# A change to a kernel

A Trainium2 kernel in Tile. Each change is traced through the code before it is run; then its result is given, and at the end why.

## The inputs

From the reference program:

~~~python
D_MODEL = 1024
BATCH = 1
SEQ = 1024
DEPTH = 1
ATT_HEADS = 8
ATT_KV_HEADS = 2
ATT_HEAD_DIM = 64
ATT_GROUP = ATT_HEADS // ATT_KV_HEADS
WINDOW = 128
ATT_BLOCK = 128
RET_HEADS = 4
RET_KEY_DIM = 128
RET_VAL_DIM = 256
RET_CHUNK = 128
D_FF = -(-8 * D_MODEL // (3 * 256)) * 256
EPS = 1e-6
ATT_Q_W = ATT_HEADS * ATT_HEAD_DIM
ATT_KV_W = ATT_KV_HEADS * ATT_HEAD_DIM
RET_QK_W = RET_HEADS * RET_KEY_DIM
RET_V_W = RET_HEADS * RET_VAL_DIM
IN_WIDTHS = (ATT_Q_W, ATT_KV_W, ATT_KV_W, RET_QK_W, RET_QK_W, RET_V_W, RET_V_W, D_MODEL, D_MODEL)
D_IN = sum(IN_WIDTHS)
HEAD_DIM = 64
D_MIX = D_MODEL
D_ATTN = D_MIX // 2
D_SGU = D_MIX - D_ATTN
N_ATTN_HEADS = D_ATTN // HEAD_DIM
N_SGU_GROUPS = D_SGU // HEAD_DIM
SGU_GROUP_DIM = D_SGU // N_SGU_GROUPS
D_IN_PROJ = 3 * D_ATTN + 2 * D_SGU
DILATED_BRANCHES = ((128, 1), (512, 4), (2048, 16))
SGU_CHUNK = 128
D_FF_2 = 4 * D_MODEL
N_REL_BUCKETS = 32
REL_MAX_DISTANCE = 1024
RMS_EPS = 1e-6
LN_EPS = 1e-5
NEG_INF = -1e30
def setup_inputs(seed=0):
    out = dict(first_inputs(seed))
    for name, value in second_inputs(seed + 1).items():
        if name != "x":
            out[name + "_2"] = value
    return out
def setup_inputs(seed=0):
    import zlib
    import numpy as np
    out = dict(_drawn_inputs(seed))
    spreads = {}
    factors = {'norm_mix': 2.763,
     'att_sinks': 28.688,
     'ret_gn_gain': 6.773,
     'norm_ffn': 3.451,
     'sgu_ln_b_2': 5.431}
    for name, (base, spread) in spreads.items():
        noise = np.random.default_rng([zlib.crc32(name.encode()), seed]).standard_normal(out[name].shape)
        drawn = base * np.exp(spread * noise) if base else spread * noise
        out[name] = __import__('jax').numpy.asarray(drawn.astype(out[name].dtype))
    for name, factor in factors.items():
        out[name] = (out[name] * factor).astype(out[name].dtype)
    return out
~~~

## The kernel

This version passes the check below. Parts that the changes do not touch are left out, as marked.

~~~python
from collections import deque
from contextlib import ExitStack
import numpy as np
import concourse.bass as bass
import concourse.tile as tile
from concourse import mybir
from concourse._compat import with_exitstack
F32 = mybir.dt.float32
F32R = mybir.dt.float32r
AF = mybir.ActivationFunctionType
ALU = mybir.AluOpType
PSUM = bass.MemoryType.PSUM
DRAM = bass.MemoryType.DRAM
P = 128
D = 1024
SEQ = 1024
NT = SEQ // P
DFF = 2816
DFF2 = 4096
EPS = 1e-6
LN_EPS = 1e-5
BIG = 3.0e38
# ... lines 23 to 30 stand in the diff
L_BIAS = L_CLS + L_BAND
def _constants():
    c = {}
    ident = np.eye(P, dtype=np.float32)
    j = np.arange(P)[:, None].astype(np.float64)
    i = np.arange(P)[None, :].astype(np.float64)
    dect, dq = [], []
    for h in range(4):
        lg = RET_LOG_G[h]
        dect.append(np.where(i >= j, np.exp(-lg * (j + 1.0)), 0.0) * 128.0 ** -0.5)
# ... lines 41 to 48 left out
    c["c_alibi"] = np.concatenate(
        [np.where(ok, -8.0 * slopes[h] * dist, -8.0e30) for h in range(8)], axis=1
    ).astype(np.float32)
    def bucket(rel):
# ... lines 53 to 56 left out
        return np.where(rel > 0, 16, 0) + np.where(n < 8, n, large)
# ... lines 58 to 73 left out
class Act:
    def __init__(self, k, name, nkt):
        self.k, self.name, self.nkt = k, name, nkt
        self.t = {}
        self.missing = set()
    def expect(self, tiles):
        self.missing |= set(tiles)
    def ensure(self, tiles):
        while self.missing & set(tiles):
            self.k.pump()
    def pair(self, kp, half):
        if (kp, half) not in self.t:
            self.t[(kp, half)] = (
                self.k.S(f"{self.name}h{kp}_{half}", [P, 2, 512], F32R),
                self.k.S(f"{self.name}l{kp}_{half}", [P, 2, 512], F32R),
            )
        return self.t[(kp, half)]
    def half(self, kt, half):
        self.ensure(range(4 * half, 4 * half + 4))
        h, l = self.t[(kt // 2, half)]
        return h[:, kt % 2, :], l[:, kt % 2, :]
    def tok(self, kt, t):
        self.ensure([t])
# ... lines 97 to 105 stand in the diff
        self.tc, self.nc, self.a = tc, tc.nc, a
        self.cp = ctx.enter_context(tc.tile_pool(name="cp", bufs=1))
        self.sp = ctx.enter_context(tc.tile_pool(name="sp", bufs=self.NS))
        self.rp = ctx.enter_context(tc.tile_pool(name="rp", bufs=2))
        self.hp = ctx.enter_context(tc.tile_pool(name="hp", bufs=6))
        self.mp = ctx.enter_context(tc.tile_pool(name="mp", bufs=24))
        self.pm = ctx.enter_context(tc.tile_pool(name="pm", bufs=4, space=PSUM))
        self.pt = ctx.enter_context(tc.tile_pool(name="pt", bufs=3, space=PSUM))
        self.pv = ctx.enter_context(tc.tile_pool(name="pv", bufs=1, space=PSUM))
        self.dp = ctx.enter_context(tc.tile_pool(name="dp", bufs=1, space=DRAM))
        self.n = 0
        self.pend, self.act = deque(), []
        self.chunks, self.pieces = [], []
        self.raw, self.raw_next, self.raw_live = {}, 0, 0
        self.n_split, self.n_used = 0, 0
        self.ready = {}
        self.ahead = 1
        self.mid_pump = True
        self.oldest, self.most = False, 99
        self.late, self.open = [], set()
        self.new = 1
        self.low = self.nc.vector
    def nm(self, s):
        self.n += 1
        return f"{s}_{self.n}"
    def S(self, name, shape=(P, 1024), dt=F32):
        return self.sp.tile(list(shape), dt, tag="s", name=self.nm(name))
    def H(self, name, shape=(P, 512), dt=F32):
        return self.hp.tile(list(shape), dt, tag="h", name=self.nm(name))
    def M(self, name, n):
        return self.mp.tile([P, 8], F32, tag="m", name=self.nm(name))[:, :n]
    def PM(self, name):
        return self.pm.tile([P, 512], F32, tag="mm", name=self.nm(name))
    def PS(self, name):
        return self.PM(name)
    def PT(self, name):
        return self.pt.tile([P, 4, P], F32, tag="tp", name=self.nm(name))
    def PV(self, name):
        return self.pv.tile([P, 512], F32, tag="pv", name=self.nm(name))
    def pump(self, new=None):
        old = list(self.act)
        if self.oldest:
            for g in old:
                self._step(g)
            old = []
        for _ in range(self.new if new is None else new):
            if not self.pend or len(self.act) >= self.most:
                break
            g = self.pend.popleft()
            self.act.append(g)
            self._step(g)
        for g in reversed(old):
            self._step(g)
# ... lines 159 to 169 left out
    def add_piece(self, key, ck, shape, src):
        def emit(r):
            hi = self.S("wh", shape, F32R)
            lo = self.S("wl", shape, F32R)
# ... lines 174 to 180 left out
    def split(self, hi, lo, s, late=False):
        self.nc.scalar.copy(hi, s)
        def rest():
            e.tensor_tensor(lo, s, hi.bitcast(F32), ALU.subtract)
        e = self.low
        if late:
            self.late.append(rest)
        else:
            rest()
    def flush(self, n=None):
        n = len(self.late) if n is None else n
        ops, self.late = self.late[:n], self.late[n:]
        for op in ops:
            op()
# ... lines 195 to 197 left out
            r = self.rp.tile([P, 2048], F32, tag="raw", name=self.nm("raw"))
# ... lines 199 to 203 left out
    def split_next(self):
        key, ck, emit = self.pieces[self.n_split]
# ... lines 206 to 219 left out
    def tick(self):
        n = len(self.late)
        for _ in range(2):
            if self.n_split < len(self.pieces) and self.n_split - self.n_used < self.ahead:
                self.split_next()
        self.flush(n)
    def get(self, key):
        while key not in self.ready:
            self.flush()
            self.split_next()
        if key in self.open:
            self.flush()
        self.n_used += 1
        return self.ready.pop(key)
# ... lines 234 to 239 left out
        for u, key in enumerate(keys):
# ... lines 241 to 243 left out
    def t2_chunk(self, wa, ca, wb, cb, keys):
        def load(s):
            return lambda r: r.rearrange("p (k s c) -> p k s c", k=8, s=2)[:, :, s, :]
        va = wa[:, ca : ca + P].rearrange("(k p) c -> p k c", p=P)
        vb = wb[:, cb : cb + P].rearrange("(k p) c -> p k c", p=P)
        ck = self.add_chunk([(load(0), va), (load(1), vb)])
        for u, key in enumerate(keys):
# ... lines 251 to 256 left out
        for u, key in enumerate(keys):
# ... lines 258 to 260 left out
    def s_chunks(self, specs):
# ... lines 262 to 280 left out
        for i in range(len(specs)):
            for n in ((2, 5, 1, 3, 6) if i == 0 else (1, 3, 6)):
                put(i, n)
            nxt = i + 1 < len(specs)
            if nxt:
                put(i + 1, 2)
            if nxt:
# ... lines 288 to 293 left out
    def s_emits(self, view, form):
# ... lines 295 to 298 left out
        def fin(src):
            t = self.S("ws", [P, 2, 4, P], F32R)
            self.split(form(t[:, 0]), form(t[:, 1]), src, late=True)
            return t[:, 0], t[:, 1]
        def comb(key, f):
            def e(r):
                tmp[key] = t = form(self.H("tc", [P, 4, P]))
# ... lines 306 to 308 left out
        sub = lambda o, x, y: nc.vector.tensor_tensor(o, x, y, ALU.subtract)
# ... lines 310 to 315 left out
            7: comb("t3", lambda r, t: sub(t, blk(r, 1, 1), blk(r, 0, 1))),
            4: comb("t4", lambda r, t: sub(t, blk(r, 1, 0), tmp["t2"])),
        }
    def d_chunks(self, w, k0, m, key, order):
        nc = self.nc
        view = lambda r: r[:, : 512 * m].rearrange("p (k c) -> p k c", k=m)
        apart = order.index(2) < order.index(6)
# ... lines 323 to 328 stand in the diff
        def piece(p, j):
            ks = slice(2 * j, min(2 * j + 2, m))
            n = ks.stop - ks.start
            def blk(kh, ch):
                if ck[kh, ch] not in self.raw:
                    self.flush()
                    self.load_raw(ck[kh, ch])
                return view(self.raw[ck[kh, ch]])[:, ks, :]
            def t1():
                tmp[j] = self.S("wt", [P, n, 512])
                sub(tmp[j], blk(0, 1), blk(0, 0))
            def emit(r):
                if apart and p == order[0] and j == 0:
                    for i in range(nj):
# ... lines 343 to 349 stand in the diff
                elif p == 3:
                    sub(blk(0, 1), blk(1, 1), blk(0, 1))
                src = (tmp[j] if p in (5, 6) or p == 4 and not apart else own[j] if p == 4 or p == 2 and apart
                       else view(r)[:, ks, :])
                hi = self.S("wh", [P, n, 512], F32R)
                lo = self.S("wl", [P, n, 512], F32R)
                self.split(hi, lo, src, late=True)
                if apart and p == 6:
                    def t4(t=tmp.pop(j)):
                        sub(own[j], own[j], t)
                    self.late.append(t4)
                elif not apart and p == 1:
                    t1()
                elif not apart and p == 2:
                    sub(tmp[j], src, tmp[j])
                if p == 4:
                    (own if apart else tmp).pop(j)
                return hi, lo
            self.add_emit(f"{key}:{p}_{j}", ck[at[p]] if p in at else None, emit)
        for p in order:
            for j in range(nj):
                piece(p, j)
    def upgrade(self, X, S):
        nc = self.nc
        add = lambda o, x, y: nc.vector.tensor_tensor(o, x, y, ALU.add)
        sub = lambda o, x, y: nc.vector.tensor_tensor(o, x, y, ALU.subtract)
        while X.missing:
            yield
        late = []
        def put(i, kp, t):
            hi, lo = self.S(f"S{i}h", [P, 2, 512], F32R), self.S(f"S{i}l", [P, 2, 512], F32R)
            nc.scalar.copy(hi, t)
            S.t[(i, kp)] = (hi, lo)
            late.append((lo, t, hi.bitcast(F32)))
        def rest():
            sub(*late.pop(0))
# ... lines 386 to 416 left out
        S.ready = True
    def s_group(self, ps, w, ops, first):
        nc = self.nc
        hi, lo = w
        for i, (xh, xl) in enumerate(ops):
# ... lines 422 to 424 left out
    def s_run(self, X, S, pairs, at={}):
# ... lines 426 to 428 left out
        A = lambda kh, th: [X.half(4 * kh + i, th) for i in range(4)]
# ... lines 430 to 494 left out
    def t_group(self, ps, w, X, half, kts, cs=0):
        nc = self.nc
        hi, lo = w
        n = len(kts)
        for i, kt in enumerate(kts):
            xh, xl = X.half(kt, half)
            wh, wl = hi[:, kt, cs : cs + P], lo[:, kt, cs : cs + P]
# ... lines 502 to 506 left out
    def t_unit(self, w, X, evac, kts=range(8)):
        for half in range(2):
# ... lines 509 to 513 left out
    def m_group(self, ps, X, t, ws, mid=None):
        nc = self.nc
        n = len(ws)
        for i, (kt, wh, wl) in enumerate(ws):
            xh, xl = X.tok(kt, t)
            nc.tensor.matmul(ps, xh, wh, start=(i == 0), stop=False)
            nc.tensor.matmul(ps, xh, wl, start=False, stop=False)
            nc.tensor.matmul(ps, xl, wh, start=False, stop=(i == n - 1))
            if n == 8 and i == 3 and self.mid_pump:
                self.pump()
                if mid is not None:
                    mid()
# ... lines 526 to 539 left out
    def to_feat(self, xn, X, t):
        X.missing.discard(t)
        self._to_feat(xn, X, t)
    def _to_feat(self, xn, X, t):
        nc = self.nc
        for q in range(2):
            tp = self.PT("tp")
            for s in range(4):
                kt = 4 * q + s
# ... lines 549 to 558 left out
    def norm_chain(self, xt, t, g_bc, X):
        nc = self.nc
        xn = self.S("xn")
        ssq = self.M("ssq", 1)
        nc.scalar.activation(xn, xt, AF.Square, accum_out=ssq)
        r = yield from self.rstd(ssq, 1, 1.0 / D, EPS)
        nc.vector.scalar_tensor_tensor(xn, xt, r, g_bc, op0=ALU.mult, op1=ALU.mult)
# ... lines 566 to 571 left out
    def plan(self):
        a = self.a
        w_in = a["w_in"][0]
        def m_full(w, c0, key):
            for c in range(2):
                self.m_chunk(w, 4 * c, 4, c0, 512, [f"{key}_{2 * c}", f"{key}_{2 * c + 1}"])
        for c in range(2):
            m_full(w_in, O_RV + 512 * c, f"rv{c}")
# ... lines 580 to 586 left out
        for c in range(2):
# ... lines 588 to 592 left out
            for u in range(2):
                def src(hi, lo, r, u=u):
                    return hi, lo, r.rearrange("p (k c) -> p k c", k=4)[:, :, u * 256 : u * 256 + 256]
                self.add_piece(f"ao{2 * c + u}", ck, [P, 4, 256], src)
        self.d_chunks(a["w_ret_o"][0], 0, 4, "ro", ORD_R)
        self.d_chunks(a["w_out"][0], 0, 4, "wo", ORD_O)
# ... lines 599 to 604 left out
        self.s_chunks(specs)
        self.dchunks = [(0, 3), (6, 4), (14, 4)]
        for k0, m in self.dchunks:
            self.d_chunks(a["w_down"][0], k0, m, f"d{k0}", ORD_D)
        w2 = a["w_in_2"][0]
        m_full(w2, 1024, "v")
        m_full(w2, 2048, "zv")
# ... lines 612 to 619 stand in the diff
        self.s_chunks(specs)
        self.echunks = [(8 * c, 4) for c in range(4)]
        for k0, m in self.echunks:
            self.d_chunks(a["w_ff2_2"][0], k0, m, f"e{k0}", ORD_E)
    def run(self):
        nc, a = self.nc, self.a
        self.plan()
        dp = self.dp
# ... lines 628 to 631 left out
        X = Act(self, "X", 8)
        X.expect(range(NT))
        xin = a["x"][0]
        g_mix = None
        for t in range(NT):
            xt = self.S("xt")
            nc.sync.dma_start(xt, xin[t * P : (t + 1) * P, :])
            if t == 0:
                g_mix = self.bcast("gmix", a["norm_mix"][0])
            self.pend.append(self.norm_chain(xt, t, g_mix, X))
# ... lines 642 to 644 left out
        for step in "100s01s010ss":
            if step == "s":
                self.split_next()
                self.flush()
            else:
                self.pump(int(step))
        rv_d = dp.tile([SEQ, 1024], F32, name="rv_d")
        for c in range(2):
            ws = [self.get(f"rv{c}_{s}") for s in range(4)]
            wl = [(kt, ws[kt // 2][0][:, kt % 2, :], ws[kt // 2][1][:, kt % 2, :]) for kt in range(8)]
            for t in range(NT):
                if c == 1 and t >= 7:
                    self.ahead = 3
# ... lines 658 to 662 left out
                vt = self.H("vt")
# ... lines 664 to 684 left out
        tp = self.PT("tp")
        nc.tensor.transpose(tp[:, 0, 0:8], self.gnr, self.ident[0:8, 0:8])
        nc.vector.tensor_scalar(self.gn2, tp[:, 0, 0:8], 0.5, None, op0=ALU.mult)
    def block1(self, X, XS):
        nc, a, dp = self.nc, self.a, self.dp
# ... lines 690 to 741 left out
        self.ahead = 4
# ... lines 743 to 747 left out
        self.ahead = 1
# ... lines 749 to 765 left out
        self.ret_chunks, self.ret_heads, rows = 32, 4, {}
# ... lines 767 to 787 left out
        self.mid_rows = rows
# ... lines 789 to 791 left out
        self.a_ok = lambda k0, p: self.ret_heads <= (2 if p == 1 else 0) if k0 == 0 else left[0] <= {1: 12, 2: 8}.get(p, 0)
# ... lines 793 to 799 left out
        for i in range(8):
# ... lines 801 to 803 left out
            for half in range(2):
                sl = slice(512 * half, 512 * half + 512)
# ... lines 806 to 819 left out
        self.ahead = WR
# ... lines 821 to 823 left out
        def gate_load():
            if finals:
                i, th = finals.popleft()
                t, sl = self.S("gm", [P, 2, 512]), slice(512 * th, 512 * th + 512)
# ... lines 828 to 830 left out
        def ro_evac(p, s, ps):
            th, ch = self.OUT[p]
# ... lines 833 to 852 left out
        for t in range(NT):
            xt = self.S("xt")
            nc.sync.dma_start(xt, xin[t * P : (t + 1) * P, :])
            res.append(xt)
        def wo_evac(p, s, ps):
            th, ch = self.OUT[p]
            t = 4 * th + s
            sl = res[t][:, 512 * ch : 512 * ch + 512]
# ... lines 861 to 864 left out
        self.ahead = WO
        self.d_run("wo", 8, 4, ORD_O, wo_evac)
        self.ffn1(X2, x1_d)
    def ffn1(self, X, x1_d):
        nc, a, dp = self.nc, self.a, self.dp
# ... lines 870 to 887 left out
        self.ahead = 3
        S = Act(self, "S", 0)
        self.pend.append(self.upgrade(X, S))
        for half in range(2):
# ... lines 892 to 897 left out
        def gate_ev(i):
            def ev(th, c, ps, add):
                t = self.S("sg", [P, 2, 512]) if (i + c, 1 - th) not in sg else sg[i + c, 1 - th][1]
                sl = t[:, th, :]
# ... lines 902 to 908 left out
        def up_ev(i):
            def ev(th, c, ps, add):
                sl, t = sg[i + c, th]
# ... lines 912 to 925 left out
        self.ahead = 3
# ... lines 927 to 935 left out
        x2_d = [dp.tile([P, 1024], F32, name=f"x2_d{t}") for t in range(NT)]
# ... lines 937 to 939 left out
        self.ahead, self.a_ahead = WD, AD
# ... lines 941 to 943 left out
        xn = {}
        def turn(t):
            while t not in xn:
                self.pump()
            self.to_feat(xn.pop(t), Z, t)
        for ci, (k0, m) in enumerate(self.dchunks):
# ... lines 950 to 953 left out
            def evac(p, s, ps):
                th, ch = self.OUT[p]
                t = 4 * th + s
                sl = res[t][:, 512 * ch : 512 * ch + 512]
                nc.vector.tensor_tensor(sl, ps, sl, ALU.add)
                if last:
                    if p == 6:
                        self.a_ahead = AL
                    if p in (2, 4):
                        self.pend.append(self.final_chain(res[t], t, gf, gm, x2_d[t], xn))
                    if p == 4 and s > 1:
                        turn(s - 2)
                elif p in (7, 4):
                    self.a_load()
            self.d_run(f"d{k0}", k0, m, ORD_D, evac)
        v_d = dp.tile([SEQ, 512], F32, name="v_d")
        self.oldest, self.most = True, 2
        self.ahead = 1
# ... lines 972 to 978 left out
        self.oldest, self.most = False, 99
        self.block2(Z, x2_d, v_d)
    def v_group(self, Z, t, wl, v_d, mid):
        nc = self.nc
        ps = self.PM("v")
        self.m_group(ps, Z, t, wl, mid)
        self.tick()
        vt = self.H("vt")
# ... lines 987 to 991 left out
    OUT = {1: (0, 0), 5: (1, 1), 6: (0, 1), 3: (0, 1), 7: (1, 1), 2: (0, 0), 4: (1, 0)}
    def d_queue(self, mid_d, chunks, orders):
        self.mid_d, self.mid_rows, self.a_ready = mid_d, {}, {}
        self.a_todo = deque((k0, m, p, j) for (k0, m), o in zip(chunks, orders) for p in o for j in range((m + 1) // 2))
        self.a_rows = deque(k0 + (i + m * (o[0] == 2)) % (2 * m) for (k0, m), o in zip(chunks, orders) for i in range(2 * m))
        self.a_tmp, self.a_done, self.a_used, self.a_ahead = {}, 0, 0, AR
        self.a_ok = lambda k0, p: True
    def a_load(self, n=1):
        for _ in range(n):
# ... lines 1001 to 1004 left out
    def a_split(self, force=False, s=0):
        if not self.a_todo:
            return
        nc = self.nc
        k0, m, p, j = self.a_todo[0]
        if not force and self.a_done - self.a_used >= self.a_ahead - s % 2 * 2:
            return
        need = [k0 + b + i for b in ((0,) if p in (1, 6, 7) else (m,) if p in (2, 4) else (0, m))
                for i in range(2 * j, min(2 * j + 2, m))]
        while not self.a_ok(k0, p) or any(i not in self.mid_rows for i in need):
            if not force:
                return
            self.pump()
        self.a_todo.popleft()
        self.a_done += 1
        n = min(2, m - 2 * j)
        hi, lo = self.S("midh", [P, n, 512], F32R), self.S("midl", [P, n, 512], F32R)
        if p == 5:
            self.a_tmp[j] = self.S("mt", [P, n, 512])
        for i in range(n):
            r0, r1 = self.mid_rows.get(k0 + 2 * j + i), self.mid_rows.get(k0 + m + 2 * j + i)
            (a11, a21), (a12, a22) = ((r[:, 0:512], r[:, 512:1024]) if r is not None else (None, None) for r in (r0, r1))
            t = self.a_tmp[j][:, i, :] if p in (5, 6, 3) else None
            e = nc.vector if p in S_DVE and self.mid_d is None else nc.gpsimd
            if p == 5:
                e.tensor_tensor(t, a21, a22, ALU.add)
            elif p == 6:
                e.tensor_tensor(t, t, a11, ALU.subtract)
            elif p == 3:
                e.tensor_tensor(t, a12, t, ALU.subtract)
            elif p == 7:
                e.tensor_tensor(a21, a11, a21, ALU.subtract)
            self.split(hi[:, i, :], lo[:, i, :], {1: a11, 7: a21, 2: a12, 4: a22}.get(p, t), late=True)
            if p == 7:
                del self.mid_rows[k0 + 2 * j + i]
            if p == 4:
                del self.mid_rows[k0 + m + 2 * j + i]
        if p == 3:
            del self.a_tmp[j]
        self.a_ready[k0, p, j] = hi, lo
    def d_first(self):
        m = self.a_todo[0][1]
        self.a_load(m)
        for _ in range((m + 1) // 2):
            yield
            yield
# ... lines 1051 to 1089 stand in the diff
        ssq = self.M("ssq", 1)
        nc.scalar.activation(xn, xt, AF.Square, accum_out=ssq)
        r = yield from self.rstd(ssq, 1, 1.0 / D, EPS)
        nc.vector.scalar_tensor_tensor(xt, xt, r, gf, op0=ALU.mult, op1=ALU.mult)
        nc.sync.dma_start(x2_d, xt)
        yield
        ssq = self.M("ssq", 1)
        nc.scalar.activation(xn, xt, AF.Square, accum_out=ssq)
        r = yield from self.rstd(ssq, 1, 1.0 / D, EPS)
        nc.vector.scalar_tensor_tensor(xn, xt, r, gm, op0=ALU.mult, op1=ALU.mult)
        done[t] = xn
    def query_operand(self):
        nc = self.nc
        q = {}
        def put(h, ps):
            q[h] = t = self.S("qst", [P, 2, 512], F32R)
            for s in range(2):
                pr = slice(64 * s, 64 * s + 64)
                nc.scalar.copy(t[pr, s, :], ps[pr, :])
            for s in range(2):
                pr, po = slice(64 * s, 64 * s + 64), slice(64 - 64 * s, 128 - 64 * s)
                nc.vector.tensor_tensor(t[po, s, :], ps[pr, :], t[pr, s, :].bitcast(F32), ALU.subtract)
        return q, put
    def key_operand(self):
        nc = self.nc
        k = [self.S("kst", dt=F32R) for _ in range(3)]
        def put(h, ps):
            sl = slice(512 * h, 512 * h + 512)
            for s in range(2):
                pr = slice(64 * s, 64 * s + 64)
                nc.scalar.copy(k[s][pr, sl], ps[pr, :])
            for s in range(2):
                pr, po = slice(64 * s, 64 * s + 64), slice(64 - 64 * s, 128 - 64 * s)
                nc.vector.tensor_tensor(k[2][pr, sl], ps[pr, :], k[s][pr, sl].bitcast(F32), ALU.subtract)
                nc.scalar.copy(k[s][po, sl], ps[pr, :])
        return k, put
    def score(self, ps, q, k, s, q0, k0, step, nk):
# ... lines 1127 to 1132 left out
        nc.tensor.matmul(ps, t[pr, s, qc], k[2][pr, kc], start=False, stop=True, skip_group_check=True)
    def att1_quad(self, n, u, aq, ak, av, att):
# ... lines 1135 to 1137 left out
        k0 = max(0, (n - 1) * P)
# ... lines 1139 to 1145 left out
        for s in range(2):
            for j in range(2):
# ... lines 1148 to 1151 left out
                nc.scalar.activation(z[:, x, :nk], z[:, x, :nk], AF.Exp, bias=nm[:, x : x + 1], scale=-1.0,
                                     accum_out=den[:, x : x + 1])
# ... lines 1154 to 1179 left out
        at = self.H("at", [P, 2, 2, 64])
# ... lines 1181 to 1184 left out
        tp = self.PM("tq").rearrange("p (a b) -> p a b", b=P)
        for j in range(2):
            nc.tensor.transpose(tp[:, j, :], at[:, j].rearrange("p s d -> p (s d)"), self.ident)
        hi, lo = att.pair(u, n // 4)
# ... lines 1189 to 1196 left out
    def retention(self, h, qd, kT, rg_d, rows):
# ... lines 1198 to 1229 left out
                nc.tensor.matmul(po, qd[:, cs], st["S"], start=False, stop=True)
# ... lines 1231 to 1236 left out
                    nc.vector.scalar_tensor_tensor(new, st["S"], gc, kv, op0=ALU.mult, op1=ALU.add)
# ... lines 1238 to 1244 left out
        def finish():
# ... lines 1246 to 1257 left out
            for half in range(2):
                for f in range(2):
# ... lines 1260 to 1262 left out
                    sl = slice(512 * half, 512 * half + 512)
# ... lines 1264 to 1269 left out
    def bias_build(self):
        nc, a, dp = self.nc, self.a, self.dp
# ... lines 1272 to 1278 left out
        for lo, hi in ((0, L_CLS), (L_CLS, L_BIAS)):
# ... lines 1280 to 1287 left out
    def bias_load(self, off, n, name, heads=range(8)):
        d2 = self.bias_d
        per = 1024 // n
        tiles = []
# ... lines 1292 to 1299 left out
    def block2(self, Z, x2_d, v_d):
        nc, a, dp = self.nc, self.a, self.dp
        self.ahead = 2
        pieces = self.pieces8
        zv = [self.S("zv", [P, 2, 512]) for _ in range(4)]
        mv = self.mp.tile([P, 8, 2], F32, tag="mv", name="lnmv", bufs=4)
        wl = pieces("zv")
# ... lines 1307 to 1331 left out
        sgu_d = [dp.tile([P, 1024], F32, name=f"sgu_d{i}") for i in range(4)]
        for t in range(NT):
            self.pend.append(self.sgu_tile(t, zv, mv, r, ln, wsT, bT, mix_d))
        self.ahead = 1
        qs, ks = [], []
# ... lines 1337 to 1340 left out
        for i in range(4):
            mx = self.S("mix")
            nc.sync.dma_start(mx, mix_d[i])
            def gate(h, ps):
                g = self.H("g")
                nc.scalar.activation(g, ps, AF.Gelu_apprx_tanh)
                nc.vector.tensor_tensor(g, g, mx[:, 512 * h : 512 * h + 512], ALU.mult)
                nc.sync.dma_start(sgu_d[i][:, 512 * h : 512 * h + 512], g)
            self.t_unit(self.get(f"zu{i}"), Z, gate)
# ... lines 1350 to 1355 left out
        cls_d = dp.tile([SEQ, 2, 264], F32, name="cls_d")
        cls = [self.dil_quad("c", (c, qb), u, qs, ks, vc, cb, cls_d)
               for u in range(2) for qb in range(2) for c in range(4)]
        for i in range(2):
            k, put = self.key_operand()
            ks.append(k)
            self.t_unit(self.get(f"k{i}"), Z, put)
        w = [self.get(f"k{i}") for i in (2, 3)]
        self.ahead = 0
        puts = []
        for i in range(2):
            k, put = self.key_operand()
            ks.append(k)
            puts.append(put)
        for half in range(2):
            if half == 1:
                vc_load(0)
                cb += self.bias_load(0, 384, "cb", range(4))
                self.pend.extend(cls)
            for i in range(2):
                ps = self.PM("mm")
                self.t_group(ps, w[i], Z, half, range(8))
                puts[i](half, ps)
                if half == 1 and i == 0:
                    for c in range(1, 4):
                        vc_load(c)
# ... lines 1382 to 1390 stand in the diff
            nc.sync.dma_start(vb[m // 2][0 : hi - lo, m % 2, :], v_d[lo:hi, :])
# ... lines 1392 to 1462 stand in the diff
        nc.vector.tensor_tensor(ssq, sq[:, t, 0:1], sq[:, t, 1:2], ALU.add)
        r = yield from self.rstd(ssq, 1, 1.0 / D, EPS)
        nc.vector.scalar_tensor_tensor(y, y, r, gpo, op0=ALU.mult, op1=ALU.mult)
        nc.vector.tensor_tensor(xt, xt, y, ALU.add)
        nc.sync.dma_start(x3_d, xt)
        yield
        ssq = self.M("ssq", 1)
        nc.scalar.activation(y, xt, AF.Square, accum_out=ssq)
        r = yield from self.rstd(ssq, 1, 1.0 / D, EPS)
        nc.vector.scalar_tensor_tensor(y, xt, r, gpf, op0=ALU.mult, op1=ALU.mult)
        done[t] = y
    def ffn2(self, X, x3_d, turns):
        nc, a, dp = self.nc, self.a, self.dp
        mid_d = [dp.tile([P, 1024], F32, name=f"mid2_d{i}") for i in range(DFF2 // P)]
        def relu2(i, th, ps, add):
            f = self.H("f")
            src = ps
            if add is not None:
# ... lines 1481 to 1483 left out
            nc.scalar.activation(f, f, AF.Square)
            nc.sync.dma_start(mid_d[i][:, 512 * th : 512 * th + 512], f)
        self.ahead = 2
        S = Act(self, "S", 0)
        self.pend.append(self.upgrade(X, S))
        w = {}
        for half in range(2):
            for i in range(4):
                if half == 0:
                    w[i] = self.get(f"f{i}")
                ps = self.PM("f")
                self.t_group(ps, w[i], X, half, range(8))
                self.tick()
                relu2(i, half, ps, None)
                self.pump()
# ... lines 1499 to 1502 left out
        self.ahead = 3
# ... lines 1504 to 1508 left out
        self.ahead, self.a_ahead = WE, AE
        X.t.clear()
        S.t.clear()
        ys = [self.S("y2") for _ in range(NT)]
        for ci, (k0, m) in enumerate(self.echunks):
            last = ci == len(self.echunks) - 1
            if last:
                gpo = self.bcast("gpo2", a["g_post_ffn_2"][0])
            sq, yg, xs = {}, {}, {}
            def evac(p, s, ps):
                th, ch = self.OUT[p]
                t = 4 * th + s
                sl = ys[t][:, 512 * ch : 512 * ch + 512]
                if ci == 0 and p in (ORD_E[0], 5, 6, 4):
                    nc.scalar.copy(sl, ps)
                else:
                    nc.vector.tensor_tensor(sl, ps, sl, ALU.add)
                if p in (7, 4) and not last:
                    self.a_load()
                if last and p == 6:
                    self.a_ahead = AL
                if last and p in (3, 7):
                    xs[t] = self.S("x3")
                    nc.sync.dma_start(xs[t], x3_d[t])
                    sq[t] = q = self.M("osq", 2)
                    nc.scalar.activation(self.H("junk"), sl, AF.Square, accum_out=q[:, 0:1])
                    nc.gpsimd.tensor_scalar(q[:, 0:1], q[:, 0:1], 1.0 / D, EPS, op0=ALU.mult, op1=ALU.add)
                    yg[t] = self.S("yg")
                    nc.gpsimd.tensor_tensor(yg[t][:, 512 * ch : 512 * ch + 512], sl, gpo[:, 512 * ch : 512 * ch + 512], ALU.mult)
                if last and p in (2, 4):
                    nc.scalar.activation(self.H("junk"), sl, AF.Square, accum_out=sq[t][:, 1:2])
                    nc.vector.tensor_tensor(yg[t][:, 512 * ch : 512 * ch + 512], sl, gpo[:, 512 * ch : 512 * ch + 512], ALU.mult)
                    self.pend.append(self.out_chain(yg.pop(t), xs.pop(t), t, sq[t]))
            self.d_run(f"e{k0}", k0, m, ORD_E, evac)
        self.drain()
    def out_chain(self, yg, xt, t, sq):
        nc = self.nc
        r = yield from self.rstd(sq[:, 1:2], 1, 1.0 / D, sq[:, 0:1])
        for ch in range(2):
            sl = slice(512 * ch, 512 * ch + 512)
            if ch == 1 and t < 6:
                nc.scalar.activation(yg[:, sl], yg[:, sl], AF.Copy, scale=r)
                nc.gpsimd.tensor_tensor(yg[:, sl], yg[:, sl], xt[:, sl], ALU.add)
            else:
                nc.vector.scalar_tensor_tensor(yg[:, sl], yg[:, sl], r, xt[:, sl], op0=ALU.mult, op1=ALU.add)
            nc.sync.dma_start(self.a["out"][0][t * P : (t + 1) * P, sl], yg[:, sl])
    def sgu_tile(self, t, zv, mv, r, ln, wsT, bT, mix_d):
        nc = self.nc
        z = zv[t // 2][:, t % 2, :]
        nc.vector.tensor_scalar(z, z, mv[:, t, 0:1], r[:, t : t + 1], op0=ALU.subtract, op1=ALU.mult)
        nc.gpsimd.tensor_tensor(z, z, ln[:, 0, :], ALU.mult)
        nc.gpsimd.tensor_tensor(z, z, ln[:, 1, :], ALU.add)
        yield
        yield
        ps = self.PM("sgu").rearrange("p (k t) -> p k t", k=4)
        for g in range(8):
            pr = slice(64 * (g % 2), 64 * (g % 2) + 64)
            nc.tensor.matmul(ps[pr, g // 2, :], z[:, 64 * g : 64 * g + 64], wsT[:, g, :], start=True, stop=True)
# ... lines 1567 to 1588 stand in the diff
            q0, k0, step, nk, b0 = c + 512 * qb, c, 4, 256, 128 - 128 * qb
            segs = [(0, P, vt[c][:, 0, :]), (P, P, vt[c][:, 1, :])]
            co = self.H("co", [P, 264])
        else:
            n = where
            lo, hi = max(0, P * n - 64), min(SEQ, P * n + 192)
            q0, k0, step, nk, b0 = n * P, lo, 1, hi - lo, lo - (P * n - 64)
            segs = []
            for m in (n, n + 1):
                a0, a1 = max(0, P * m - 64), min(SEQ, P * m + 64)
                segs.append((a0 - lo, a1 - a0, vt[m // 2][0 : a1 - a0, m % 2, :]))
            x2 = self.S("xc", [P, 2, 264])
            nc.sync.dma_start(x2[:, 0, :], cls_d[n * P : n * P + P, u, :])
            co = x2[:, 1, :]
        sc = [self.PS("sc") for _ in range(2)]
        for j in range(2):
            for s in range(2):
                self.score(sc[s][:, 256 * j : 256 * j + nk], qs[2 * u + j], ks[2 * u + j], s, q0, k0, step, nk)
        z = self.S("z", [P, 4, 256])
        for s in range(2):
            for j in range(2):
                h, x = 4 * u + 2 * j + s, 2 * j + s
                nmc = co[:, 256 + x : 257 + x]
                nc.vector.tensor_tensor_reduce(
                    out=z[:, x, :nk], in0=sc[s][:, 256 * j : 256 * j + nk], in1=bias[h][:, b0 : b0 + nk], scale=-0.125,
                    scalar=BIG, op0=ALU.add, op1=ALU.min, accum_out=nmc)
                nc.scalar.activation(z[:, x, :nk], z[:, x, :nk], AF.Exp, bias=nmc, scale=-1.0,
                                     accum_out=co[:, 260 + x : 261 + x])
        yield
        pT = self.S("pT", [P, 8, P])
        for g in range(2):
            tp = self.PT("tp")
            for x in range(2):
                for e, (o, w, _) in enumerate(segs):
                    nc.tensor.transpose(tp[0:w, 2 * x + e, :], z[:, 2 * g + x, o : o + w], self.ident)
            if kind == "c" or segs[0][1] == segs[1][1]:
                if g == 0:
                    nc.scalar.copy(pT[:, 0:4, :], tp)
                else:
                    nc.vector.tensor_copy(pT[:, 4:8, :], tp)
            else:
                for e, (o, w, _) in enumerate(segs):
                    src = tp.rearrange("p (x e) q -> p x e q", e=2)[0:w, :, e, :]
                    dst = pT[:, 4 * g : 4 * g + 4, :].rearrange("p (x e) q -> p x e q", e=2)[0:w, :, e, :]
                    if g == 0:
                        nc.scalar.copy(dst, src)
                    else:
                        nc.vector.tensor_copy(dst, src)
        yield
        pv = self.PV("pv")
# ... lines 1639 to 1644 left out
        if kind == "c":
            nc.sync.dma_start(cls_d.rearrange("(j r) u c -> r j u c", r=4)[c, P * qb : P * qb + P, u, :], co)
            return
        d, e = (self.mp.tile([P, 2, 4], F32, tag="d2", name=self.nm("d2"), bufs=6) for _ in range(2))
        mn, rc = self.M("mn", 4), self.M("rc", 4)
        nc.vector.tensor_tensor(mn, x2[:, 0, 256:260], x2[:, 1, 256:260], ALU.min)
        nc.vector.tensor_tensor(d, mn[:, None, :].to_broadcast([P, 2, 4]), x2[:, :, 256:260], ALU.subtract)
        nc.scalar.activation(e, d, AF.Exp)
        yield
        nc.vector.tensor_tensor(d, e, x2[:, :, 260:264], ALU.mult)
        nc.vector.tensor_tensor(rc, d[:, 0, :], d[:, 1, :], ALU.add)
        nc.vector.reciprocal(rc, rc)
        nc.gpsimd.tensor_tensor(e, e, rc[:, None, :].to_broadcast([P, 2, 4]), ALU.mult)
        for i in range(2):
            v = x2[:, i, 0:256].rearrange("p (h d) -> p h d", d=64)
            nc.gpsimd.tensor_tensor(v, v, e[:, i, :, None].to_broadcast([P, 4, 64]), ALU.mult)
        nc.gpsimd.tensor_tensor(co[:, 0:256], co[:, 0:256], x2[:, 0, 0:256], ALU.add)
# ... lines 1662 to 1675 stand in the diff
        Kern(ctx, tc, args).run()
_INS = ['x', 'norm_mix', 'w_in', 'att_sinks', 'ret_gn_gain', 'w_att_o', 'w_ret_o', 'w_out', 'norm_ffn', 'w_gate',
        'w_up', 'w_down', 'final_norm', 'g_pre_mix_2', 'w_in_2', 'sgu_ln_g_2', 'sgu_ln_b_2', 'sgu_w_2', 'sgu_b_2',
        'w_out_2', 'g_post_mix_2', 'g_pre_ffn_2', 'w_ff1_2', 'w_ff2_2', 'g_post_ffn_2', 'rel_bias_2']
_OUT = (1, 1024, 1024)
def kernel(**inputs):
    import concourse.bacc as _bacc
# ... lines 1683 to 1687 left out
    for name, arr in data.items():
        arrays[f"in_{name}_dram"] = arr
        args[name] = nc.dram_tensor(f"in_{name}_dram", arr.shape, mybir.dt.from_np(arr.dtype), kind="ExternalInput").ap()
    args["out"] = nc.dram_tensor("out_0_dram", _OUT, F32, kind="ExternalOutput").ap()
# ... lines 1692 to 1695 left out
~~~

## The check

Each version is built for the chip and then run in the instruction-level simulator with its race detector on. The run must end, and the outputs must be finite and agree with the reference within bounds. A version can fail by a data race, a semaphore race, a deadlock, NaN or inf, wrong values, a read of memory that it has not written, or a refusal by the build. The simulator fills memory that was never written with NaN and refuses most reads of bytes that still belong to an earlier tile. Tile gives a tile its slot at its first write; tiles of one tag take their slots in the order in which the code first writes them, while other ready work may be reordered; a deadlock over slots is found when the kernel is built.

## Change 1, to the kernel above

~~~diff
--- before.py
+++ after.py
@@ -23,8 +23,10 @@
 O_AQ, O_AK, O_AV, O_RQ, O_RK, O_RV, O_RG, O_GA, O_GR = 0, 512, 640, 768, 1280, 1792, 2816, 3840, 4864
 RET_LOG_G = np.log(1.0 - np.exp2(-5.0 - np.arange(4, dtype=np.float64)))
 ORD_R, ORD_O, ORD_D, ORD_E = (1, 2, 5, 6, 3, 7, 4), (1, 2, 5, 6, 3, 7, 4), (1, 5, 6, 3, 2, 7, 4), (1, 5, 6, 3, 2, 7, 4)
+ORD_P = (2, 1, 5, 6, 3, 7, 4)
 S_DVE = (5,3)
 FL = 8
+TQ, WP, WQ, AQ = 2, 1, 2, 4
 WAO, WR, WO, WD, WE, AR, AD, AE, AL = 2, 2, 2, 2, 2, 4, 4, 4, 4
 L_CLS = 512
 L_BAND = 384
@@ -97,9 +99,6 @@
         h, l = self.t[(kt // 2, t // 4)]
         o = (t % 4) * P
         return h[:, kt % 2, o : o + P], l[:, kt % 2, o : o + P]
-class MixAct(Act):
-    def ensure(self, tiles):
-        super().ensure([x for t in tiles for x in (t, ("s", t))])
 class Kern:
     NS = 43
     def __init__(self, ctx, tc, a):
@@ -323,6 +322,7 @@
         ck = {(kh, ch): self.add_chunk([self.w_cols(w, k0 + m * kh, m, 512 * ch, 512)])
               for kh, ch in ((0, 0), (0, 1), (1, 1), (1, 0))[: 3 if apart else 4]}
         at = {1: (0, 0), 3: (1, 1), 7: (0, 1), 2: (0, 0) if apart else (1, 0)}
+        assert order[1] != 5 or not apart
         tmp, own = {}, {}
         sub = lambda o, x, y: nc.gpsimd.tensor_tensor(o, x, y, ALU.subtract)
         nj = (m + 1) // 2
@@ -343,7 +343,7 @@
                         r0, k = (k0 + m + 2 * i) * P, min(2, m - 2 * i)
                         own[i] = self.S("wr", [P, k, 512])
                         nc.sync.dma_start(own[i], w[r0 : r0 + k * P, 0:512].rearrange("(k p) c -> p k c", p=P))
-                if p == 2 and apart:
+                if p == order[1] and apart:
                     t1()
                 elif p == 6:
                     sub(tmp[j], blk(1, 1), tmp[j])
@@ -612,8 +612,7 @@
         for nm, c0 in (("q", 0), ("zu", 1536), ("k", 512)):
             for i in range(2):
                 self.t_chunk(w2, c0 + 256 * i, [f"{nm}{2 * i}", f"{nm}{2 * i + 1}"])
-        for ch in range(2):
-            m_full(a["w_out_2"][0], 512 * ch, f"wp{ch}")
+        self.d_chunks(a["w_out_2"][0], 0, 4, "wp", ORD_P)
         for i in range(2):
             self.t_chunk(a["w_ff1_2"][0], 256 * i, [f"f{2 * i}", f"f{2 * i + 1}"])
         specs = [(f"F{i}", a["w_ff1_2"][0], P * i, P * i + P) for i in range(4, DFF2 // P, 2)]
@@ -1051,39 +1050,40 @@
             self.a_split(True)
         self.flush()
     def d_run(self, key, k0, m, order, evac, feat=False):
-        nc = self.nc
-        nj = (m + 1) // 2
         acc = {}
         for p in order:
-            while (k0, p, nj - 1) not in self.a_ready:
-                self.a_split(True)
+            ops = self.d_ops(key, k0, m, p)
+            if p in (5, 2):
+                acc[p] = [self.PT("db").rearrange("p a b -> p (a b)") for _ in range(3)] + [self.PV("db")]
+            elif p == 1:
+                acc[p] = [self.PM("da") for _ in range(4)]
+            else:
+                acc[p] = acc[5 if p == 3 else 1]
+            for s in range(4):
+                self.d_tile(acc[p][s], s, ops, m, p, feat)
+                evac(p, s, acc[p][s])
+                self.pump()
+    def d_ops(self, key, k0, m, p):
+        nj = (m + 1) // 2
+        while (k0, p, nj - 1) not in self.a_ready:
+            self.a_split(True)
+        self.flush()
+        self.a_used += nj
+        return [self.a_ready.pop((k0, p, j)) for j in range(nj)], [self.get(f"{key}:{p}_{j}") for j in range(nj)]
+    def d_tile(self, ps, s, ops, m, p, feat=False):
+        nc = self.nc
+        for kt in range(m):
+            (xh, xl), (wh, wl) = ((z[:, kt % 2] for z in q[kt // 2]) for q in ops)
+            if feat:
+                xh, xl, wh, wl = wh, wl, xh, xl
+            xh, xl = xh[:, P * s : P * s + P], xl[:, P * s : P * s + P]
+            nc.tensor.matmul(ps, xh, wh, start=(kt == 0 and p in (1, 5, 2)), stop=False, skip_group_check=True)
+            nc.tensor.matmul(ps, xh, wl, start=False, stop=False, skip_group_check=True)
+            nc.tensor.matmul(ps, xl, wh, start=False, stop=(kt == m - 1), skip_group_check=True)
+        if self.late:
             self.flush()
-            A = [self.a_ready.pop((k0, p, j)) for j in range(nj)]
-            self.a_used += nj
-            W = [self.get(f"{key}:{p}_{j}") for j in range(nj)]
-            if p == 1 or p == order[0]:
-                acc = [self.PM("da") for _ in range(4)]
-                acc1 = acc
-            elif p in (5, 2):
-                acc = [self.PT("db").rearrange("p a b -> p (a b)") for _ in range(3)] + [self.PV("db")]
-                acc5 = acc
-            else:
-                acc = acc5 if p == 3 else acc1
-            for s in range(4):
-                for kt in range(m):
-                    (xh, xl), (wh, wl) = ((z[:, kt % 2] for z in q[kt // 2]) for q in (A, W))
-                    if feat:
-                        xh, xl, wh, wl = wh, wl, xh, xl
-                    xh, xl = xh[:, P * s : P * s + P], xl[:, P * s : P * s + P]
-                    nc.tensor.matmul(acc[s], xh, wh, start=(kt == 0 and p in (1, 5, 2)), stop=False, skip_group_check=True)
-                    nc.tensor.matmul(acc[s], xh, wl, start=False, stop=False, skip_group_check=True)
-                    nc.tensor.matmul(acc[s], xl, wh, start=False, stop=(kt == m - 1), skip_group_check=True)
-                if self.late:
-                    self.flush()
-                self.tick()
-                self.a_split(s=s)
-                evac(p, s, acc[s])
-                self.pump()
+        self.tick()
+        self.a_split(s=s)
     def final_chain(self, xt, t, gf, gm, x2_d, done):
         nc = self.nc
         xn = self.S("xn")
@@ -1382,9 +1382,8 @@
                 self.pump()
         w.clear()
         cb += self.bias_load(0, 384, "cb", range(4, 8))
-        MX = MixAct(self, "mx", 8)
-        MX.expect(range(NT))
-        MX.expect(("s", t) for t in range(NT))
+        rows = {i: self.S("mx") for i in range(4)}
+        mixed = set()
         vb = [self.S("vb", [P, 2, 512]) for _ in range(5)]
         for m in range(9):
             lo, hi = max(0, P * m - 64), min(SEQ, P * m + 64)
@@ -1392,71 +1391,68 @@
         bb = self.bias_load(L_CLS, 256, "bb")
         while self.pend:
             self.pump()
-        ys = []
+        self.d_queue(None, [(0, 4)], [ORD_P])
+        self.mid_rows = rows
+        self.a_ok = lambda k0, p: p == 2 or all((1, n) in mixed for n in range(4 if p == 1 else 8))
+        ys = {}
         sq = self.mp.tile([P, 8, 2], F32, tag="mv", name="msq", bufs=4)
-        def wp_group(t, ch, wl):
-            if ch == 0:
-                ys.append(self.S("y"))
-            ps = self.PM("wp")
-            self.m_group(ps, MX, t, wl)
-            if ch == 0 or t >= 5:
-                self.tick()
+        x3_d = [dp.tile([P, 1024], F32, name=f"x3_d{t}") for t in range(NT)]
+        X3 = Act(self, "h3", 8)
+        X3.expect(range(NT))
+        xs, xn = {}, {}
+        def turn(t):
+            while t not in xn:
+                self.pump()
+            self.to_feat(xn.pop(t), X3, t)
+        def wp_evac(p, s, ps):
+            th, ch = self.OUT[p]
+            t = 4 * th + s
+            if p in (2, 5):
+                ys[t] = self.S("y")
             sl = ys[t][:, 512 * ch : 512 * ch + 512]
-            nc.scalar.copy(sl, ps)
-            nc.scalar.activation(self.H("junk"), sl, AF.Square, accum_out=sq[:, t, ch : ch + 1])
+            if p in (2, 5, 6, 4):
+                nc.scalar.copy(sl, ps)
+            else:
+                nc.vector.tensor_tensor(sl, ps, sl, ALU.add)
+            x = 4 * (p == 7) if p in (6, 7) and s == 3 else t + 1 if p in (3, 4) and s < 3 else None
+            if x is not None:
+                xs[x] = self.S("x2")
+                nc.sync.dma_start(xs[x], x2_d[x])
+            if p in (1, 3, 7, 4):
+                nc.scalar.activation(self.H("junk"), sl, AF.Square, accum_out=sq[:, t, ch : ch + 1])
+            if p in (3, 4):
+                self.pend.append(self.post_chain(ys[t] if p == 4 else ys.pop(t), xs.pop(t), t, sq, gpo, gpf, x3_d[t], xn))
+            if p == 4:
+                turn(s)
         FIRST = 12
         self.low = nc.gpsimd
-        wl = None
         for u in range(2):
             for n in range(NT):
-                self.pend.append(self.dil_quad("b", n, u, qs, ks, vb, bb, cls_d, MX))
+                self.pend.append(self.dil_quad("b", n, u, qs, ks, vb, bb, cls_d, rows, mixed))
                 self.pump()
                 i = NT * u + n
-                if i == 7:
-                    self.pend.append(self.sgu_in(0, sgu_d, MX))
-                if i in (5, 7, 9, 11):
+                if i == 6:
+                    for k in range(4):
+                        rows[4 + k] = self.S("sgr")
+                        nc.sync.dma_start(rows[4 + k], sgu_d[k])
+                if i in (8, 10):
+                    self.a_split(True)
                     self.ahead += 1
                     self.tick()
                 if i >= FIRST:
                     if i == FIRST:
-                        wl = pieces("wp0")
-                    self.ahead = 0
-                    wp_group(i - FIRST, 0, wl)
-                if i == 13:
-                    self.pend.append(self.sgu_in(1, sgu_d, MX))
+                        ops = self.d_ops("wp", 0, 4, 2)
+                    self.ahead = WP if i > FIRST + 1 else 0
+                    ps = self.PM("wp")
+                    self.d_tile(ps, i - FIRST, ops, 4, 2)
+                    wp_evac(2, i - FIRST, ps)
+                    self.pump(0)
         gpo = self.bcast("gpo", a["g_post_mix_2"][0])
         gpf = self.bcast("gpf", a["g_pre_ffn_2"][0])
-        x3_d = [dp.tile([P, 1024], F32, name=f"x3_d{t}") for t in range(NT)]
-        xs = []
-        X3 = Act(self, "h3", 8)
-        X3.expect(range(NT))
-        self.ahead = 2
         self.low = nc.vector
-        xn = {}
-        LAG = 2
-        def turn(t):
-            while t not in xn:
-                self.pump()
-            self.to_feat(xn.pop(t), X3, t)
-        self.oldest, self.most = True, 2
-        for ch in range(2):
-            if ch == 1:
-                wl = pieces("wp1")
-            for t in range(NT):
-                if ch == 0 and t < 2 * NT - FIRST:
-                    continue
-                if ch == 1:
-                    xt = self.S("x2")
-                    nc.sync.dma_start(xt, x2_d[t])
-                    xs.append(xt)
-                wp_group(t, ch, wl)
-                if ch == 1:
-                    self.pend.append(self.post_chain(ys[t], xs[t], t, sq, gpo, gpf, x3_d[t], xn))
-                    if t >= LAG:
-                        turn(t - LAG)
-                    self.pump()
-        self.oldest, self.most = False, 99
-        self.ffn2(X3, x3_d, [lambda t=t: turn(t) for t in range(NT - LAG, NT)])
+        self.ahead, self.a_ahead = WQ, AQ
+        self.d_run("wp", 0, 4, ORD_P[1:], wp_evac)
+        self.ffn2(X3, x3_d, [lambda t=t: turn(t) for t in range(4, NT)])
     def post_chain(self, y, xt, t, sq, gpo, gpf, x3_d, done):
         nc = self.nc
         ssq = self.M("ssq", 1)
@@ -1567,22 +1563,7 @@
         m = self.H("mx", [P, 4, P])
         nc.vector.tensor_tensor(m, ps, bT, ALU.add)
         nc.sync.dma_start(mix_d[:, :, t * P : t * P + P].rearrange("k p t -> p k t"), m)
-    def sgu_in(self, half, sgu_d, MX):
-        def load(i):
-            r = self.H("sgr")
-            self.nc.sync.dma_start(r, sgu_d[i][:, 512 * half : 512 * half + 512])
-            return r
-        nxt = load(0)
-        yield
-        for i in range(4):
-            r, nxt = nxt, (load(i + 1) if i < 3 else None)
-            yield
-            hi, lo = MX.pair(2 + i // 2, half)
-            self.flush()
-            self.split(hi[:, i % 2, :], lo[:, i % 2, :], r, late=True)
-        self.flush()
-        MX.missing -= {("s", 4 * half + t) for t in range(4)}
-    def dil_quad(self, kind, where, u, qs, ks, vt, bias, cls_d, MX=None):
+    def dil_quad(self, kind, where, u, qs, ks, vt, bias, cls_d, rows=None, mixed=None):
         nc = self.nc
         if kind == "c":
             c, qb = where
@@ -1662,14 +1643,12 @@
         yield
         yield
         yield
-        tp = self.PM("tq").rearrange("p (a b) -> p a b", b=P)
+        tp = self.PT("tq") if u == 1 and n >= TQ else self.PM("tq").rearrange("p (a b) -> p a b", b=P)
         for j in range(2):
             nc.tensor.transpose(tp[:, j, :], co[:, P * j : P * j + P], self.ident)
-        hi, lo = (z[:, :, (n % 4) * P : (n % 4) * P + P] for z in MX.pair(u, n // 4))
-        nc.scalar.copy(hi, tp[:, 0:2, :])
-        nc.vector.tensor_tensor(lo, tp[:, 0:2, :], hi.bitcast(F32), ALU.subtract)
-        if u == 1:
-            MX.missing.discard(n)
+        for j in range(2):
+            (nc.scalar.copy if j == 0 else nc.vector.tensor_copy)(rows[2 * u + j][:, P * n : P * n + P], tp[:, j, :])
+        mixed.add((u, n))
 @with_exitstack
 def kernel_body(ctx: ExitStack, tc: tile.TileContext, args: dict):
     with tc.manual_schedule():
~~~

### Trace

1. Hunks in order.
   - Constants: `ORD_P = (2,1,5,6,3,7,4)` and `TQ, WP, WQ, AQ = 2, 1, 2, 4`.
   - `MixAct` is removed.
   - `d_chunks`: an assert, and `t1()` moves from `p == 2` to `p == order[1]`.
   - `plan`: `w_out_2` becomes seven-product pieces "wp".
   - `d_run` is divided into `d_ops` and `d_tile`, and its accumulators (pm 4, pt 3, pv 1) are chosen by `p`.
   - `block2`: `rows` of four "mx" and four "sgr" tiles replace the split pairs. `d_queue`, `wp_evac`, new `x2` loads and four deferred turns are added.
   - `sgu_in` is removed. `dil_quad` takes `rows, mixed`, and its last transposes use PT when `u == 1 and n >= TQ`.

2. Weight pieces. For ORD_P, index(2)=0 is below index(6)=3, so `apart` is true. Three chunks load and `own` holds block (1,0).
   - p=2, j=0 is `order[0]`, so both `own` tiles are DMA'd before `src = own[j]`.
   - p=1 then splits (0,0) and runs `t1`: tmp = (0,1)-(0,0). Could the (0,0) raw be gone? p=2 and p=1 both register on `at[...] = (0,0)`, and `t1` runs inside the last emits of that chunk. This is the position it had under ORD_R.
   - p=6 gives (1,1)-tmp, late `t4` gives own-tmp, p=3 rewrites (0,1), p=7 reads it, and p=4 reads own.
   - For ORD_R and ORD_O, `order[1]` is 2, as before. For ORD_D and ORD_E, `apart` is false. Closed.

3. Accumulators in `d_run`. For orders starting with 1: p=1 takes four PM, p=2 and p=5 take three PT and a PV, p=3 takes `acc[5]`, and 6, 7, 4 take `acc[1]`. These match the old choices. With `ORD_P[1:]`, p=2 is absent and used its own PM "wp" tiles earlier. `start=(kt == 0 and p in (1, 5, 2))` opens each bank once, and each tile owns a bank, so the Trainium skill's warning on two open groups in one bank is met.

4. Algebra in `wp_evac`.
   - (0,0): p=2 copies, p=1 adds.
   - (0,1): p=6 copies P1+P6, p=3 adds P5+P3.
   - (1,1): p=5 copies, p=7 adds P1+P6+P7.
   - (1,0): p=4 copies the full `acc[1]`.
   - Each half is initialised before an add. `ys` is created at p=2 for t=0..3 and at p=5 for t=4..7.
   - Squares: t<4 has column 0 at p=1 and column 1 at p=3. t>=4 has column 1 at p=7 and column 0 at p=4. Both precede `post_chain`.

5. `x2` loads. p=6, s=3 loads 0. p=3, s=0..2 loads 1..3. p=7, s=3 loads 4. p=4, s=0..2 loads 5..7. `xs.pop(t)` therefore always finds its key. `gpo` and `gpf` are bound before p=3 calls the closure.

6. Left operand. `rows[2 * u + j]` reproduces k-tiles 0..3 and `rows[4 + k]` = `sgu_d[k]` gives 4..7, as the old pairs did.
   - At i=8 and i=10, `a_split(True)` takes (2,0) and (2,1), needing rows 4..7, loaded at i=6.
   - p=1 needs (1,0..3) in `mixed`. p=5 and later need all eight. The dict is the same object as `mid_rows`, and deletions start at p=7, after all quads.
   - Does p=6 overwrite `t` before p=5's late `lo`? `d_ops` flushes after forced splits and `d_tile` flushes before each unforced one. Closed.
   - GpSimd sees only SBUF there; the PSUM reads of `tp` are on ScalarE and VectorE.

7. PSUM slots: can a pending quad want PM while `acc[1]` holds all four? A quad takes seven steps, with `sc` in step 1, `tp` in step 2, `pv` in step 3 and `tq` in step 7.
   - Quad 9 (u=1, n=1, the last with a PM `tq`): steps 1,2,3 at i=9,10,11, steps 4,5 at 12, steps 6,7 at 13. It is finished before p=1.
   - Quad 15: steps 1,2 at i=15, then 3..6 in the four p=1 pumps. Step 7 comes from the `self.pump()` in the forced p=5 `a_split`, where `a_ok` demands (1,7). That is inside `d_ops`, before `acc[5]` takes PT and PV. Its PT `tq` therefore precedes them.
   - `turn` uses PT only at p=4, after p=3 has read `acc[5]` for the last time. No cycle.

8. Slots of tag "s" (43), in emission order.
   - i=7: qs 6 (half 0 of u=0 ended at n=3), ks 12, bb 2, vb 5, rows 2, sgr 4 make 31. In flight: x2 7, z 2, pT 2. Total 42. The counts for qs and bb assume two query tiles per unit and four 256-wide heads per bias tile; their loops are partly left out.
   - i=8 frees qs 4 and ks 6, after quad 7's scores at i=7. `midh/midl/wh/wl` and two `wr` add 6, and i=10 adds 4.
   - i=11: before it, fixed 23 at most, pieces 10, flight 8 make at most 41. x2 makes at most 42, then the scores free two qs; the peak stays at 42.

9. i=14: qs 2, ks 6, bb 1, vb 3, rows 4, sgr 4 (20), pieces 10, y 2, quads 10..13 with one pT 5: 37. x2 and z make 39. Quad 13's third step frees a pT and vb[2], and quad 10 ends, leaving 36. The tick adds wh, wl, wt (39), y 40, pT 41. Within 43. At i=15 the scores free eight.

10. During `d_run`: at p=5, s=2, rows 8, ys 7, own 2, `gpo` and `gpf` 2, a_tmp 2, weights 8, left splits 10 make 39. At p=6, s=3, with a_tmp and wt gone, rows 6, ys 8, own 2, `gpo` and `gpf` 2, weights 8, left splits 10, x2 1 make 37. At p=4, X3's first half adds 8 while rows and ys fall. No slot cycle.

11. Hand-over to `ffn2`: four turns instead of two. p=4 calls `turn(0..3)`, so half 0 of X3 is complete for `X.half(kt, 0)`. The lines that consume `turns` are left out, so whether all four run before half 1 is not shown. The first loop has four half-0 trips, which would suit four turns.

12. DRAM and SBUF ordering: `sgu_d`, `x2_d` and `x3_d` are Tile tiles, so their accesses are tracked, and no manual semaphore is touched. Uncovered bytes: p=1 reads columns 0:512 only after n=0..3 of u=1 (u=0 ended earlier), p=5 reads the rest after all. No NaN source appears.

13. Weighing: no printed line yields a fault. The riskiest new accesses are the quads' late PSUM tiles beside four held PM banks, closed by `self.PT("tq") if u == 1 and n >= TQ` and by the pump in `d_ops`. Slots are tight at 42 of 43, and the turn consumer is unseen; a deadlock would be the likeliest failure. The forecast is a pass.

Verdict before the run: it passes the check (chance of passing: 77 in 100).

### Result

The version passed the check.

## Why change 1 passed

A near version deadlocked:

~~~text
DeadlockException: Deadlock detected!
Tile raw_2652_15361 (needed by I-15362, InstDMACopy from kernel.py::199) is waiting for a slot of tag 'raw' of pool 'rp' (bufs=2); all of that tag's slots are held by raw_2209_13113, raw_2601_15093.
Tile tq_2621_15201 (needed by I-15202, InstMatmult from kernel.py::1648) is waiting for a slot of tag 'mm' of pool 'pm' (bufs=4); all of that tag's slots are held by da_2602_15095, da_2603_15096, da_2604_15097, da_2605_15098.
If the tiles on a line above must be live at the same time, raise bufs= for their tag or give some of them another tag.
  line 1671, in kernel: with tile.TileContext(nc) as tc:
~~~

From that version to this one:

~~~diff
--- before.py
+++ after.py
@@ -27,5 +27,5 @@
 S_DVE = (5,3)
 FL = 8
-WP, WQ, AQ = 1, 2, 4
+TQ, WP, WQ, AQ = 2, 1, 2, 4
 WAO, WR, WO, WD, WE, AR, AD, AE, AL = 2, 2, 2, 2, 2, 4, 4, 4, 4
 L_CLS = 512
@@ -1644,5 +1644,5 @@
         yield
         yield
-        tp = self.PM("tq").rearrange("p (a b) -> p a b", b=P)
+        tp = self.PT("tq") if u == 1 and n >= TQ else self.PM("tq").rearrange("p (a b) -> p a b", b=P)
         for j in range(2):
             nc.tensor.transpose(tp[:, j, :], co[:, P * j : P * j + P], self.ident)
~~~

The tightest place is PSUM at the hand-over from the band quads to `d_run("wp", 0, 4, ORD_P[1:], wp_evac)`. Product 1 takes all four slots of tag `mm` with `self.PM("da")` and keeps them until product 4, because 6, 7 and 4 reuse `acc[1]`. The last quads are still pending then, and their final step needs a bank for `tq`.

In the near version that bank came from `PM`. The message says so: `tq_2621_15201` waits for tag `mm`, whose slots are held by `da_2602_15095` to `da_2605_15098`. Those are freed only by products that, through `self.a_ok`, need every `(1, n)` in `mixed`, which is set after that same `tq`. The `raw` line is likely a consequence: weight pieces behind the blocked work cannot release their raw tiles.

In this version `self.PT("tq") if u == 1 and n >= TQ` sends the late quads to tag `tp`. It has three slots, not held by accumulators until product 5 takes them, and `d_ops` for product 5 pumps until all eight quads are in `mixed` before `acc[5]` is allocated. So the late `tq` tiles are written first. The rule, that a tile waits for a slot of its tag in written order, comes from the check's text and the message.

On a chip. No chip run of this version is shown, and a pass in the simulator leaves that open.

The trace in hindsight. The forecast was right. Step 7 decided it: it followed the last quad to its `tq`, found the four held PM banks and closed them with the PT choice and the pump inside `d_ops`. Its claim that quad 9 ends before product 1 fits TQ = 2. No step's conclusion is shown false, but step 8 has a slip: by its own count of six `qs` tiles at i=7, i=8 frees two of them and leaves four, which is also the figure inside its "fixed 23"; it does not free four. The slot totals of steps 8 and 9 rest partly on left-out loops for `qs` and `bb`, as step 8 says, and were not needed to the unit; the pass settles only that no slot cycle exists. Step 11 left open who consumes the four `turns`; the pass settles that too, for the simulator.

To carry over. When a matmul scheme holds every slot of a PSUM tag across several products, check that each pending generator that those products wait for can take its remaining PSUM tiles from another tag, and that the slots of this tag are not handed out to tiles that are freed only after those generators are done.
